# A change to a kernel

A Trainium2 kernel in raw Bass. Each change is traced through the code before it is run; then its result is given, and at the end why.

## The inputs

From the reference program:

~~~python
D_MODEL = 1024
BATCH = 1
SEQ = 512
DEPTH = 2
CTX_LEN = 256
GRID_W = 64
HEAD_DIM = 64
N_MIXERS = 4
GROUP_WIDTH = D_MODEL // N_MIXERS
GROUP_HEADS = GROUP_WIDTH // HEAD_DIM
Q_BLOCK = 128
MLA_NOPE = HEAD_DIM
MLA_ROPE = HEAD_DIM // 2
MLA_V = HEAD_DIM
MLA_KV_RANK = D_MODEL // 8
SWA_KV_HEADS = GROUP_HEADS // 2
SWA_WINDOW = 128
SWA_BLOCK = 128
NA_KH = 8
NA_KW = 16
NA_QB_W = 16
NA_KB_W = NA_QB_W + NA_KW
RET_CHUNK = 128
PEER_HEADS = 8
PEER_NKEYS = 128
PEER_EXPERTS = PEER_NKEYS * PEER_NKEYS
PEER_TOPK = 16
PEER_DKEY = 256
PEER_TOKEN_BLOCK = 128
ADA_CHUNKS = 6
ROPE_BASE = 10000.0
EPS = 1e-6
NEG_INF = -1e30
IN_SPLITS = (
    GROUP_HEADS * (MLA_NOPE + MLA_ROPE),
    MLA_KV_RANK,
    MLA_ROPE,
    GROUP_HEADS * HEAD_DIM,
    SWA_KV_HEADS * HEAD_DIM,
    SWA_KV_HEADS * HEAD_DIM,
    GROUP_WIDTH,
    GROUP_WIDTH,
    GROUP_WIDTH,
    GROUP_WIDTH,
    GROUP_WIDTH,
    GROUP_WIDTH,
    GROUP_WIDTH,
    GROUP_WIDTH,
)
def setup_inputs(seed: int = 0) -> dict:
    key = jax.random.key(seed)
    ks = jax.random.split(key, 26)
    f32 = jnp.float32
    L, D, H = DEPTH, D_MODEL, GROUP_HEADS
    nrm = lambda k, shape, s: jax.random.normal(k, shape, f32) * s
    gain = lambda k, shape: 1.0 + 0.02 * jax.random.normal(k, shape, f32)
    decay0 = jnp.asarray(np.log(2.0 ** (5 + np.arange(H)) - 1.0), f32)
    return {
        "x": nrm(ks[0], (BATCH, SEQ, D), 1.0),
        "c": nrm(ks[1], (BATCH, D), 1.0),
        "ctx": nrm(ks[2], (BATCH, CTX_LEN, D), 1.0),
        "c_ctx": nrm(ks[3], (D,), 1.0),
        "ada_w": nrm(ks[4], (L, D, ADA_CHUNKS * D), 0.5 * D ** -0.5),
        "ada_b": nrm(ks[5], (L, ADA_CHUNKS * D), 0.01),
        "norm_mix_g": gain(ks[6], (L, D)),
        "w_in": nrm(ks[7], (L, D, IN_WIDTH), D ** -0.5),
        "mla_kv_norm_g": gain(ks[8], (L, MLA_KV_RANK)),
        "mla_w_ukv": nrm(ks[9], (L, MLA_KV_RANK, H * (MLA_NOPE + MLA_V)), MLA_KV_RANK ** -0.5),
        "swa_sink": nrm(ks[10], (L, H), 0.5),
        "na_rpb": nrm(ks[11], (L, H, 2 * NA_KH - 1, 2 * NA_KW - 1), 0.1),
        "ret_decay_f": decay0 + nrm(ks[12], (L, H), 0.1),
        "ret_decay_b": decay0 + nrm(ks[13], (L, H), 0.1),
        "ret_gn_f": gain(ks[14], (L, GROUP_WIDTH)),
        "ret_gn_b": gain(ks[15], (L, GROUP_WIDTH)),
        "mix_beta": gain(ks[16], (L, D)),
        "w_out": nrm(ks[17], (L, D, D), D ** -0.5),
        "norm_ffn_g": gain(ks[18], (L, D)),
        "peer_wq": nrm(ks[19], (L, D, PEER_HEADS * PEER_DKEY), D ** -0.5),
        "peer_k1": nrm(ks[20], (L, PEER_NKEYS, PEER_DKEY // 2), (PEER_DKEY // 2) ** -0.5),
        "peer_k2": nrm(ks[21], (L, PEER_NKEYS, PEER_DKEY // 2), (PEER_DKEY // 2) ** -0.5),
        "peer_u": nrm(ks[22], (L, PEER_EXPERTS, D), D ** -0.5),
        "peer_v": nrm(ks[23], (L, PEER_EXPERTS, D), 0.5),
        "final_norm_g": gain(ks[24], (D,)),
    }
def setup_inputs(seed=0):
    import zlib
    import numpy as np
    out = dict(_drawn_inputs(seed))
    spreads = {}
    factors = {'ada_b': 2.798,
     'norm_mix_g': 4.054,
     'mla_kv_norm_g': 8.0,
     'swa_sink': 8.0,
     'na_rpb': 8.0,
     'ret_gn_f': 7.492,
     'ret_gn_b': 7.307,
     'mix_beta': 5.813,
     'norm_ffn_g': 24.704,
     'final_norm_g': 8.216}
    for name, (base, spread) in spreads.items():
        noise = np.random.default_rng([zlib.crc32(name.encode()), seed]).standard_normal(out[name].shape)
        drawn = base * np.exp(spread * noise) if base else spread * noise
        out[name] = jnp.asarray(drawn.astype(out[name].dtype))
    for name, factor in factors.items():
        out[name] = (out[name] * factor).astype(out[name].dtype)
    return out
~~~

## The kernel

This version passes the check below. Parts that the changes do not touch are left out, as marked.

~~~python
from contextlib import ExitStack
import numpy as np
import concourse.bass as bass
from concourse import mybir
F32 = mybir.dt.float32
U32 = mybir.dt.uint32
ALU = mybir.AluOpType
ACT = mybir.ActivationFunctionType
AX = mybir.AxisListType.X
P = 128
D = 1024
KD = D // P
LAYERS = 2
NCTX, NLAT = 256, 512
TILES = (NCTX + NLAT) // P
CT = NCTX // P
TOK = NCTX + NLAT
# ... lines 18 to 26 left out
CH = 512
GROUP_K = 4
WRING = 3
# ... lines 30 to 32 left out
MOD_ORDER = ("mla", "swa", "na")
MOD_PAIRS = {"mla": (0, 1, 3, 4, 6, 7, 9, 10), "swa": (0, 2, 4, 6, 8, 10), "na": (0, 2, 4, 6, 8, 10)}
MOD_KINDS = {"mla": (0, MOD_FIRST, 8), "swa": (1, 0, 6), "na": (1, 6, 6)}
MOD_MOST = 8
MOD_WIDE = 2 * (MOD_MOST - 1)
PH, NKEYS, TOPK = 8, 128, 16
SLOTS = PH * TOPK
# ... lines 40 to 44 left out
HEADS_UPFRONT = 2
# ... lines 46 to 51 left out
AHEAD_TILES = TILES - 1
# ... lines 53 to 55 left out
UVRING = 9
DGRING = 8
BATCH = 2
# ... lines 59 to 123 left out
def first_layer_counts():
    c = {}
    for value, names in (
# ... lines 127 to 148 left out
        (2 * HEADS_UPFRONT + len(AHEAD), "nq nqe"),
        (2 * HEADS_UPFRONT, "ns nse"),
    ):
        for name in names.split():
# ... lines 153 to 160 stand in the diff
def query_done(n_, j):
    if n_:
        return next(q for q in range(REST_PAIRS) if KD * 2 * PH * (q + 1) // REST_PAIRS >= KD * (j + 1))
    return (KD * (j + 1) - 1 - 2 * KD * HEADS_UPFRONT) // BLOCKS_A_PAIR
# ... lines 165 to 178 left out
def rows_early(layer):
    return 3 if groups(layer)[1] else TILES - CT
# ... lines 181 to 183 left out
def nb_(which, layer):
    return 2 * TILES * layer + TILES * which
def width(spans):
    return sum(w for _, w in spans)
def build(nc, a, out):
    ctx = ExitStack()
    with ctx:
# ... lines 191 to 193 left out
        def S(name):
            if name not in sems:
                sems[name] = ctx.enter_context(nc.semaphore(name))
            return sems[name]
        xs = sb("xs", [P, TILES, D])
        hT = sb("hT", [P, KD, TOK])
        yT = sb("yT", [P, KD, TOK])
        wring = sb("wring", [P, WRING, GROUP_K, CH])
        ident = sb("ident", [P, P])
# ... lines 203 to 214 left out
        stat = sb("stat", [P, 4, 8])
        att = sb("att", [P, 6, 32])
        X_WORDS = 101 * 256
        X = sb("X", [P, X_WORDS])
        ps = ctx.enter_context(nc.psum_tensor("ps", [P, 8, 512], F32))
        def view(at, shape, dt=None):
            n = int(np.prod(shape))
            assert at + n <= X_WORDS, (at, shape)
            v = X[:, at:at + n]
            if dt is not None:
                v = v.bitcast(dt)
            if len(shape) == 2:
                v = v.rearrange("p (a b) -> p a b", b=shape[1])
            elif len(shape) == 3:
                v = v.rearrange("p (a b c) -> p a b c", b=shape[1], c=shape[2])
            elif len(shape) == 4:
                v = v.rearrange("p (a b c d) -> p a b c d", b=shape[1], c=shape[2], d=shape[3])
            return v
        K = 256
# ... lines 234 to 244 left out
        ckvT = view(63 * K, [TOK]); kr_cols = ckvT[0:32, :]; ckv = view(66 * K, [TILES, P])
        rq = view(0, [2, TOK]); rk = view(6 * K, [2, TOK]); rkr = view(12 * K, [TILES, GW])
        rv = view(18 * K, [TILES, GW]); gate = view(24 * K, [TILES, 2 * GW])
        qd = view(42 * K, [2, 2, TOK]); dt_ = view(54 * K, [2, HEADS, P]); rtab = view(58 * K, [4, P])
# ... lines 249 to 255 stand in the diff
        krrow = view(69 * K, [TILES, MLA_QK])
        rsm = sb("rsm", [P, 64])
        uvr = view(0, [UVRING, 2 * D])
        qTb = view(72 * K, [2, NLAT]); stage = view(76 * K, [2, NLAT])
        nrow = view(72 * K, [2, D]); spill = view(72 * K, [2, CH])
        scn = view(80 * K, [2, 2, NKEYS])
        tk = view(82 * K, [2, NKEYS]); cand = view(83 * K, [TOPK, TOPK]); cand2 = view(84 * K, [TOPK * TOPK])
        oh = view(85 * K, [TOPK, TOPK]); v12 = view(86 * K, [2, TOPK]); i12 = view(86 * K + 32, [2, TOPK], U32)
        i12f = view(86 * K + 64, [2, TOPK]); pos = view(86 * K + 96, [TOPK], U32); pab = view(86 * K + 112, [2, TOPK], U32)
# ... lines 265 to 274 stand in the diff
        gstage = small[:, 2 * SLOTS:3 * SLOTS]; istage = small[:, 3 * SLOTS:4 * SLOTS].bitcast(U32)
        top = small[:, 4 * SLOTS:5 * SLOTS].rearrange("p (h k) -> p h k", k=TOPK)
        gx = small[:, 5 * SLOTS:7 * SLOTS].rearrange("p (a b) -> p a b", b=SLOTS)
        istage_2 = small[:, 7 * SLOTS:8 * SLOTS].bitcast(U32)
        istages = (istage, istage_2)
        def by_columns(g):
            return wring[:, g % WRING, :, :].rearrange("p a b -> p (a b)").rearrange("p (k n) -> p k n", n=CH // 2)
        counts = first_layer_counts()
        def B(name, layer):
            return counts[name] if layer else 0
        scores_d = nc.dram_tensor("scores", (TILES, P, 2 * PH, NKEYS), F32, kind="Internal").ap()
        ahead_d = nc.dram_tensor("ahead", (len(AHEAD), P, CH), F32, kind="Internal").ap()
        mods = nc.dram_tensor("mods", (LAYERS, 2, 6 * D), F32, kind="Internal").ap()
        block = ctx.enter_context(nc.Block())
        LAST = LAYERS - 1
        first_out = [0, CT]
        @block.sync
        def _(sp):
            sp.dma_start(cE, a["c"]).then_inc(S("c_in"), 16)
            done, halves = [], [0]
            def send(L, w, col, name, count, split):
                for half in range(2):
                    g = len(done)
                    if g >= WRING:
                        sp.wait_ge(S(done[g - WRING][0]), done[g - WRING][1])
                    w3 = w.rearrange("(k p) n -> p k n", p=P)
                    if split:
                        sp.dma_start(wring[:, g % WRING, :, :], w3[:, half * GROUP_K:(half + 1) * GROUP_K, col:col + CH]).then_inc(S(f"w{g % WRING}"), 16)
                    else:
                        c0 = col + half * CH // 2
                        sp.dma_start(by_columns(g), w3[:, :, c0:c0 + CH // 2]).then_inc(S(f"w{g % WRING}"), 16)
                    if split and half == 0:
                        halves[0] += 1
                        done.append(("w_half", halves[0]))
                    elif split:
                        done.append((name, B(name, L) + count))
                    else:
                        done.append((name, B(name, L) + count - (0 if half else 2)))
# ... lines 313 to 315 left out
            sp.dma_start(xs[:, CT:TILES, :], a["x"].rearrange("(t p) d -> p t d", p=P)).then_inc(S("in"), 16)
            sp.dma_start(swam[:, :, :], a["c_swa"].rearrange("p (a b) -> p a b", b=P)).then_inc(S("in"), 16)
            sp.dma_start(ptab[:, :], a["c_pos"]).then_inc(S("in"), 16)
            sp.dma_start(rope16[:, :, :, :, :].rearrange("p a b c d -> p (a b c d)"), a["c_rope16"]).then_inc(S("in"), 16)
            sp.dma_start(rope32[:, :, :, :, :].rearrange("p a b c d -> p (a b c d)"), a["c_rope32"]).then_inc(S("in"), 16)
            sp.dma_start(iota[:, :], a["c_iota"]).then_inc(S("in"), 16)
            for c in range(1, MOD_FIRST):
                send(0, a["ada_w"][0], c * CH, "mpp", c + 1, True)
            for L in range(LAYERS):
                made = TILES - first_out[L]
                stream = [(a["w_in"][L], col, name, count, split) for col, name, count, split in (
                    (C_QCKV, "c0", TILES, True), (C_SWA, "c1", TILES, True), (C_NAQK, "c2", 4, False),
                    (C_NAV_RQ, "c3", 4, False), (C_RKV, "c4", len(made_late(L)), True), (C_GATE, "c5", made if L == 0 else 1, True))]
                after = {}
# ... lines 330 to 337 stand in the diff
                        send(*m)
                    if L and i == 3:
                        sp.wait_ge(S("sd0"), B("sd0", L))
                        sp.wait_ge(S("sd1"), B("sd1", L))
                        sp.wait_ge(S("a_o"), att_base("na", L) // 2)
                        for dst, n0, n1, c0, c1 in ((rkr[:, 0:AHEAD_TILES, :], 0, AHEAD_TILES, 0, GW),
                                                    (rv[:, 0:AHEAD_TILES, :], 0, AHEAD_TILES, GW, 2 * GW),
# ... lines 345 to 350 stand in the diff
                    send(L, a["w_in"][L + 1], C_RKV, "nq", 2 * HEADS_UPFRONT + AHEAD_TILES, True)
                    send(L, a["w_in"][L + 1], C_GATE, "nq", 2 * HEADS_UPFRONT + len(AHEAD), True)
            for t in range(TILES - CT):
                sp.wait_ge(S("fin"), t + 1)
                sp.dma_start(out[t * P:(t + 1) * P, :], xs[:, CT + t, :]).then_inc(S("out"), 16)
            sp.wait_ge(S("out"), 16 * (TILES - CT))
        @block.tensor
        def _(pe):
            wg = [0]
            def take(n=2):
                g = wg[0]
                for i in range(n):
                    pe.wait_ge(S(f"w{(g + i) % WRING}"), 16 * ((g + i) // WRING + 1))
                wg[0] += n
                return g
            def wsl(g, k, c0, c1):
                return wring[:, (g + k // GROUP_K) % WRING, k % GROUP_K, c0:c1]
            def rows_chunk(L, tiles, ready, between=None, ctx_from=0, free=None):
                for half in range(2):
                    g = take(1)
                    order = [(i, kk) for kk in range(GROUP_K) for i in range(len(tiles))]
                    if half:
                        order.sort()
                    for i, kk in order:
                        k, t = half * GROUP_K + kk, tiles[i]
                        if k == 0 and free:
                            free(t)
                        c0 = ctx_from if L == LAST and t < CT else 0
                        m = pe.matmul(ps[:, t, c0:CH], hT_or_y[0][:, k, t * P:(t + 1) * P],
                                      wring[:, g % WRING, kk, c0:CH], start=(k == 0), stop=(k == KD - 1))
                        if k == KD - 1 and t != tiles[-1]:
                            m.then_inc(ready, 1)
                    if half == 0:
                        m.then_inc(S("w_half"), 1)
                        if between:
                            between()
                m.then_inc(ready, 1)
            hT_or_y = [hT]
            for L in range(LAYERS):
# ... lines 390 to 417 left out
                def late_parts(kind, i):
# ... lines 419 to 421 left out
                    at = MOD_WIDE - 2 * i
# ... lines 423 to 519 left out
                def attention(kind):
                    ab = att_base(kind, L)
                    items = attention_items(kind, L)
                    N = len(items)
# ... lines 524 to 532 left out
                    def scores(i):
# ... lines 534 to 538 left out
                        at = 0
                        for first, w in spans:
                            done = 0
# ... lines 542 to 664 left out
                for i in range(n + 1):
# ... lines 666 to 674 left out
                    if i >= 1:
# ... lines 676 to 688 left out
                        m.then_inc(S("ro"), 1)
                    if i >= 4:
                        turn_out(i - 4)
                pe.wait_ge(S("oc"), B("oc", L) + n)
                def last_outputs():
# ... lines 694 to 740 stand in the diff
                def query(group, n_, j, k):
                    c0, N, at = group[0] * P, len(group) * P, later_cols(n_, j)
                    if k == 0:
# ... lines 744 to 751 left out
                    if k == KD - 1:
                        m.then_inc(S("fq"), 1)
# ... lines 754 to 834 left out
        def _(act):
# ... lines 836 to 844 left out
            for L in range(LAYERS):
# ... lines 846 to 848 left out
                if L:
                    act.wait_ge(S("layer"), L)
                def load_bias(c):
                    act.dma_start(adab[0:1, c % 2, :], a["ada_b"][0:1, c * CH:(c + 1) * CH]).then_inc(S(f"ab{c % 2}"), 16)
                def load_late_bias(kind):
                    M, c, n_ = MOD_KINDS[kind]
                    act.dma_start(mod_late[1][0:n_, :], a["ada_b"][M:M + 1, c * CH:(c + n_) * CH].rearrange("o (c n) -> (o c) n", n=CH)).then_inc(S("ab0"), 16)
                def head_rows(c):
                    act.wait_ge(S("mpp"), c + 1)
                    if c >= 2:
                        act.wait_ge(S("mps"), c - 1)
                        load_bias(c)
                    nc.scalar.activation(mrow[:, c % 2, :], ps[:, 6 + c % 2, :], ACT.Copy).then_inc(S("mpc"), 1)
# ... lines 862 to 868 stand in the diff
                    M, c, n_ = MOD_KINDS[kind]
                    act.wait_ge(S("mpp"), B("mpp", M) + c + n_)
                    if b:
                        act.wait_ge(S("bst"), 32 * b)
                    nc.scalar.activation(mod_late[0], ps[:, 6, :], ACT.Copy).then_inc(S("bpc"), 1)
                def late_out(kind):
                    b = MOD_ORDER.index(kind)
                    M, c, n_ = MOD_KINDS[kind]
                    act.wait_ge(S("bps"), b + 1)
                    if b + 1 < len(MOD_ORDER):
                        load_late_bias(MOD_ORDER[b + 1])
                    nc.scalar.activation(mod_late[0][0:2 * MOD_MOST, :], ps[0:2 * MOD_MOST, 6, :], ACT.Copy).then_inc(S("brow"), 1)
# ... lines 881 to 909 stand in the diff
                    act.wait_ge(S("in"), 16 * 7)
                    squares(0, range(TILES))
                    head_rows(2)
                    head_shift(1)
                    head_rows(3)
                def norm(tag, tiles):
                    for i, t in list(enumerate(tiles))[AHEAD_TILES if L else 0:]:
                        act.wait_ge(S("n_ht"), nb_(tag, L) + i + 1)
                        b = 2 * (i % 2)
                        nc.scalar.activation(hT[:, :, t * P:(t + 1) * P],
                                             ps[:, b:b + 2, :].rearrange("p a (k q) -> p (a k) q", q=P), ACT.Copy).then_inc(S("n_hT"), 1)
# ... lines 921 to 970 left out
                def attention(kind):
                    ab = att_base(kind, L)
                    items = attention_items(kind, L)
                    N = len(items)
# ... lines 975 to 1065 left out
                if L < LAST:
                    act.wait_ge(S("bst"), 32 * len(MOD_ORDER))
                for j in range(len(tiles) + 4):
                    if j < len(tiles):
                        act.wait_ge(S("oc"), B("oc", L) + j + 1)
                        if j:
                            act.wait_ge(S("gv"), B("gv", L) + j)
                        nc.scalar.activation(osq, on[:, j % 3, :], ACT.Square).then_inc(S("osq"), 1)
                    if 1 <= j <= len(tiles):
                        act.wait_ge(S("gv"), B("gv", L) + j)
                        nc.scalar.activation(rsm[:, 20:28], rsm[:, 12:20], ACT.Sqrt, scale=1.0 / HD, bias=eps[:, 0:1]).then_inc(S("gr"), 1)
                    if j >= 4:
                        q, t = j - 4, tiles[j - 4]
                        act.wait_ge(S("ryt"), B("ryt", L) + q + 1)
# ... lines 1080 to 1089 stand in the diff
                    nc.scalar.activation(hT[:, :, t * P:(t + 1) * P], ps[:, b:b + 2, :].rearrange("p a (k q) -> p (a k) q", q=P), ACT.Copy).then_inc(S("n_hT"), 1)
                def first_query_out(j):
# ... lines 1092 to 1098 stand in the diff
                    act.wait_ge(S("fq"), B("fq", L) + 2 * PH * n_ + j + 1)
                    if n_ or j >= 2:
                        act.wait_ge(S("fs"), B("fs", L) + 2 * PH * n_ + j - 1)
                    nc.scalar.activation(qTb[:, j % 2, at:N], ps[:, 4 + j % 2, at:N], ACT.Copy).then_inc(S("fqe"), 1)
# ... lines 1103 to 1114 left out
                        act.wait_ge(S(f"istg{before % 2}"), B(f"istg{before % 2}", L) + PH * (before // 2) + hb + 1)
                    act.dma_start(scn[:, h % 2, :, :], scores_d[i + lo, :, 2 * h:2 * h + 2, :]).then_inc(S(f"sl{h % 2}"), 16)
                def exp_head(i, h):
# ... lines 1118 to 1129 stand in the diff
                query_out(first, 0, 2)
                query_out(first, 0, 3)
                for i in range(rows_early(L), len(tiles)):
                    row_out(i)
                exp_head(0, 1)
                if L < LAST:
                    act.wait_ge(S("bst"), 32 * len(MOD_ORDER))
                def load_gate(s):
                    act.dma_start(gtab, mods[L, s:s + 1, 5 * D:6 * D].partition_broadcast(P).rearrange("a b (c d) -> a (b c) d", d=NCTX)).then_inc(S("gt2"), 16)
# ... lines 1139 to 1155 left out
                def expert_gelus(i, ahead):
                    with_rest = rest and i == len(first) - 1
                    for q in range(SLOTS // BATCH):
# ... lines 1159 to 1185 left out
                            act.wait_ge(S("xf"), B("xf", L) + i)
                            for t in range(CT, TILES - 1):
                                last_squares(t)
# ... lines 1189 to 1195 stand in the diff
                                    act.wait_ge(S("n_sq"), nb_(0, L + 1) + t + 1)
                                if q == NEXT_TABLES_AT + 1 + AHEAD_TILES:
                                    nc.scalar.activation(stat[:, 1, t:t + 1], stat[:, 0, t:t + 1], ACT.Sqrt, scale=1.0 / D, bias=eps[:, 0:1]).then_inc(S("n_rt"), 1)
                                if q == next_norm_at(t) + 3:
                                    act.wait_ge(S("n_ht"), nb_(0, L + 1) + t + 1)
                                    b = 4 + 2 * (t % 2)
                                    nc.scalar.activation(hT[:, :, t * P:(t + 1) * P], ps[:, b:b + 2, :].rearrange("p a (k q) -> p (a k) q", q=P), ACT.Copy).then_inc(S("n_hT"), 1)
# ... lines 1203 to 1205 left out
                    act.wait_ge(S("em"), B("em", L) + (SLOTS // BATCH) * (i + 1))
# ... lines 1207 to 1213 left out
        def _(v):
# ... lines 1215 to 1233 left out
            m.then_inc(S("silu"), 1)
            v.wait_ge(S("n_tab"), 16)
            for c in (2, 3):
# ... lines 1237 to 1243 stand in the diff
                v.wait_ge(S("frt"), t - CT + 1)
                link(v.reciprocal(stat[:, 2, t:t + 1], stat[:, 1, t:t + 1]))
                x4 = xs[:, t, :].rearrange("p (a b) -> p a b", b=NCTX)
                v.scalar_tensor_tensor(x4, x4, stat[:, 2, t:t + 1], final_gain, ALU.mult, ALU.mult).then_inc(S("fin"), 1)
            for L in range(LAYERS):
                n = f"_{L}"
                lo = first_out[L]
# ... lines 1251 to 1263 stand in the diff
                        v.wait_ge(S("n_rt"), nb_(tag, L) + i + 1)
# ... lines 1265 to 1272 stand in the diff
                def rope(x1, x2, cos, sin, tmp):
                    v.tensor_tensor(tmp[0], x1, cos, ALU.mult)
                    v.tensor_tensor(tmp[1], x2, sin, ALU.mult)
# ... lines 1276 to 1279 left out
                v.wait_ge(S("n_hT"), nb_(0, L) + TILES)
# ... lines 1281 to 1312 left out
                def attention(kind):
                    ab = att_base(kind, L)
                    items = attention_items(kind, L)
                    N = len(items)
# ... lines 1317 to 1395 left out
                for j in range(n + 3):
# ... lines 1397 to 1417 left out
                    if j >= 3:
# ... lines 1419 to 1424 left out
                        v.tensor_tensor(o, o, rsm[:, 28:36].unsqueeze(2).to_broadcast([P, 8, HD]), ALU.mult).then_inc(S("rm"), 1)
                    if 2 <= j <= n + 1:
                        q = j - 2
# ... lines 1428 to 1448 stand in the diff
                    link.then_max(m)
                    for w in halves:
# ... lines 1451 to 1492 left out
                def scores_in(group, n_, j):
                    N, at = len(group) * P, later_cols(n_, j)
# ... lines 1495 to 1498 left out
                def first_scores_in(j):
                    v.wait_ge(S("ns"), B("ns", L) + j + 1)
                    v.tensor_copy(scn[:, j // 2, j % 2, :], ps[:, 6 + j % 2, 0:P]).then_inc(S("nse"), 1)
                def staged(w):
                    return stage[:, w, 0:P]
                if L < LAST:
                    v.wait_ge(S("bst"), 32 * len(MOD_ORDER))
                v.wait_ge(S("kn"), B("kn", L) + HEADS)
                link(v.tensor_tensor(ident2, ident[:, 0:HD], ident[:, HD:P], ALU.add))
                for h in range(HEADS_UPFRONT):
                    first_scores_in(2 * h)
                    first_scores_in(2 * h + 1)
                    v.wait_ge(S("nse"), B("nse", L) + 2 * h + 2)
# ... lines 1512 to 1519 stand in the diff
                    v.wait_ge(S("em"), B("em", L) + NQ * (i + 1))
                    gj = gjunk.rearrange("p (a b) -> p a b", b=CH)
                    v.tensor_copy(gj[0:HD], ps[0:HD, 0:2, :])
                    v.tensor_copy(gj[HD:P], ps[HD:P, 2:4, :]).then_inc(S("evac"), 1)
                def accumulate(i):
# ... lines 1525 to 1529 left out
                    g4 = gjunk.rearrange("p (a b) -> p a b", b=NCTX)
                    v.tensor_tensor(g4, g4, gtab, ALU.mult).then_inc(S("xa"), 1)
                    v.wait_ge(S("xa"), B("xa", L) + i + 1)
# ... lines 1533 to 1547 stand in the diff
                    for q in range(NQ):
# ... lines 1549 to 1555 stand in the diff
                        s_ = q * BATCH
                        both = slice(s_, s_ + BATCH)
                        v.wait_ge(S("gel"), B("gel", L) + SLOTS * i + s_ + BATCH)
                        v.tensor_tensor(adot[:, both], agel[:, both], gstage[:, both], ALU.mult).then_inc(S("wt"), 1)
# ... lines 1560 to 1562 left out
                        v.tensor_tensor(dgs[:, s_ % DGRING:s_ % DGRING + BATCH, :], ident2.unsqueeze(1).to_broadcast([P, BATCH, HD]),
                                        adot[:, both].unsqueeze(2).to_broadcast([P, BATCH, HD]), ALU.mult).then_inc(S("dg"), 1)
# ... lines 1565 to 1613 left out
                v.sem_inc(S("layer"), 1)
            last_norm(TILES - 1)
        @block.gpsimd
        def _(g):
            for L in range(LAYERS):
# ... lines 1619 to 1655 left out
                for i in range(TILES - lo):
                    g.wait_ge(S("c5e"), B("c5e", L) + i + 1)
                    g.tensor_tensor(gate[:, i + lo, :], gate[:, i + lo, :], gn, ALU.mult).then_inc(S("c5d"), 1)
                g.wait_ge(S("c5d"), B("c5d", L) + TILES - lo)
                for i in range(TILES - lo):
                    o = on[:, i % 3, :]
                    g.wait_ge(S("rm"), B("rm", L) + i + 1)
                    g.tensor_tensor(o, o, gate[:, i + lo, :], ALU.mult).then_inc(S("rg"), 1)
                    g.wait_ge(S("rg"), B("rg", L) + i + 1)
                    g.tensor_tensor(o[:, 0:GW], o[:, 0:GW], o[:, GW:2 * GW], ALU.add).then_inc(S("ry"), 1)
                def gathers(i):
                    for s in range(SLOTS):
                        if s % TOPK == 0:
# ... lines 1669 to 1676 stand in the diff
                            g.sem_inc(S("asked"), 1)
                        g.indirect_dma_start(uvr[:, slot, :], None, a["uv"],
                                             bass.IndirectOffsetOnAxis(ap=istages[i % 2][:, s:s + 1], axis=0)).then_inc(S(f"uv{slot}"), 16)
# ... lines 1680 to 1684 left out
    L = LAYERS
# ... lines 1686 to 1718 left out
~~~

## The check

Each version is built for the chip and then run in the instruction-level simulator with its race detector on. The run must end, and the outputs must be finite and agree with the reference within bounds. A version can fail by a data race, a semaphore race, a deadlock, NaN or inf, wrong values, a read of memory that it has not written, or a refusal by the build. The simulator fills memory that was never written with NaN and refuses most reads of bytes that still belong to an earlier tile.

## Change 1, to the kernel above

~~~diff
--- before.py
+++ after.py
@@ -153,8 +153,10 @@
             c[name] = value
     return c
 def ring_at(layer, i, s):
-    n = SLOTS * (i + TILES * layer) + s
-    return n % UVRING, 16 * (n // UVRING + 1), (n - UVRING) // BATCH + 1
+    m, earlier = SLOTS * i + s, SLOTS * TILES * layer
+    slot = m % UVRING
+    landed = (earlier + UVRING - 1 - slot) // UVRING + m // UVRING + 1
+    return slot, 16 * landed, earlier // BATCH + (m - UVRING) // BATCH + 1
 def groups(layer):
     tiles = list(range((0, CT)[layer], TILES))
     return tiles[:FIRST_GROUP[layer]], tiles[FIRST_GROUP[layer]:]
@@ -249,7 +251,8 @@
         st = view(60 * K, [TILES, 4, P]); qdt = view(72 * K, [2, 2, P])
         kd = view(75 * K, [TILES, 2, GW]); pfb = view(75 * K, [2, 2, HEADS * P])
         on = view(87 * K, [3, 2 * GW]); osq = view(93 * K, [2 * GW]); gn = view(40 * K, [2 * GW])
-        gates = view(0, [2, D]); hrow = view(62 * K, [2, D]); junk = view(70 * K, [D])
+        gates = view(44 * K, [2, D]); hrow = view(62 * K, [2, D]); junk = view(70 * K, [D]); out_junk = view(24 * K, [D])
+        orow = view(40 * K, [2, CH]); late_half = view(64 * K, [GROUP_K, CH])
         mrow = view(87 * K, [2, CH]); adab = view(91 * K, [2, CH])
         ptab = sb("ptab", [P, 2 * P + 8])
         pick_wide = view(84 * K, [2, P]); ones_wide = view(85 * K, [P])
@@ -265,10 +268,23 @@
         pabf = view(86 * K + 144, [2, TOPK]); sel = view(86 * K + 176, [2, TOPK]); gs = view(86 * K + 208, [2, PH])
         mod_late = (yT[:, 6, 0:CH], yT[:, 7, 0:CH])
         h2 = yT[:, :, :].rearrange("p a b -> p (a b)").rearrange("p (t d) -> p t d", d=D)
-        norm_tables = ((h2[:, 0:4, :], h2[:, 4, :]), (view(44 * K, [4, D]), view(16 * K, [D])))
+        mix_rows, mix_gain = h2[:, 0:4, :], h2[:, 4, :]
+        ctx_rows, lat_rows, ffn_gain = view(52 * K, [2, D]), (view(95 * K, [D]), view(60 * K, [D])), view(20 * K, [D])
         small = view(87 * K, [D]); gjunk = view(91 * K, [D])
         ident2 = wukv[:, 0:HD]
         dgs = view(99 * K, [DGRING, HD]); gtab = view(95 * K, [4, NCTX]); final_gain = hT[:, 0:4, 0:NCTX]
+        def table(tag, s, w):
+            if tag == 0:
+                return mix_rows[:, 2 * s + w, :]
+            return lat_rows[w] if s else ctx_rows[:, w, :]
+        def table_gain(tag):
+            return ffn_gain if tag else mix_gain
+        def ffn_row(i, t):
+            return h2[:, t, :] if i else gjunk
+        def out_order(tiles):
+            return [(0, tiles[0]), (1, tiles[0])] + [(c, t) for c in range(2) for t in tiles[1:]]
+        def out_done(L, tiles, c, t):
+            return B("op", L) + out_order(tiles).index((c, t)) + 1
         def dg(rows, s):
             return dgs[rows, s % DGRING, :]
         adot = small[:, 0:SLOTS]; agel = small[:, SLOTS:2 * SLOTS]
@@ -330,8 +346,6 @@
                 if L < LAST:
                     mod = [(M, a["ada_w"][M], c * CH, "mpp", c + 1, True) for M, c in MOD_LATE]
                     after = {1: mod[0:14], 3: mod[14:20]}
-                stream += [(a["w_out"][L], c * CH, "op", (c + 1) * made, True) for c in range(2)]
-                stream += [(a["peer_wq"][L], c * CH, "fq", 4 * (c + 1), False) for c in range(4)]
                 for i, chunk in enumerate(stream):
                     send(L, *chunk)
                     for m in after.get(i, ()):
@@ -345,6 +359,27 @@
                                                     (gate[:, CT:AHEAD_TILES, :], AHEAD_TILES, len(AHEAD), 0, 2 * GW)):
                             sp.dma_start(dst, ahead_d[n0:n1, :, c0:c1].rearrange("t p n -> p t n")).then_inc(S("gt"), 16)
                 lo = first_out[L]
+                w3 = a["w_out"][L].rearrange("(k p) n -> p k n", p=P)
+                for c, half in ((0, 0), (0, 1), (1, 0)):
+                    g = len(done)
+                    sp.wait_ge(S(done[g - WRING][0]), done[g - WRING][1])
+                    sp.dma_start(wring[:, g % WRING, :, :], w3[:, half * GROUP_K:(half + 1) * GROUP_K, c * CH:(c + 1) * CH]).then_inc(S(f"w{g % WRING}"), 16)
+                    if half == 0:
+                        halves[0] += 1
+                        done.append(("w_half", halves[0]))
+                    else:
+                        done.append(("op", B("op", L) + made + 1))
+                sp.wait_ge(S("ro"), B("ro", L) + made)
+                sp.dma_start(late_half, w3[:, GROUP_K:KD, CH:2 * CH]).then_inc(S("w_late"), 16)
+                sp.wait_ge(S("bst"), 32 * len(MOD_ORDER))
+                for s in range(2):
+                    sp.dma_start(gates[:, s, :], mods[L, s:s + 1, 2 * D:3 * D].partition_broadcast(P).rearrange("a b c -> a (b c)")).then_inc(S("gt"), 16)
+                for s in range(2):
+                    for w, c in ((0, 4), (1, 3)):
+                        sp.dma_start(table(1, s, w), mods[L, s:s + 1, c * D:(c + 1) * D].partition_broadcast(P).rearrange("a b c -> a (b c)")).then_inc(S("n_tab"), 16)
+                sp.dma_start(ffn_gain, a["norm_ffn_g"][L:L + 1, :].partition_broadcast(P).rearrange("a b c -> a (b c)")).then_inc(S("n_tab"), 16)
+                for c in range(4):
+                    send(L, a["peer_wq"][L], c * CH, "fq", 4 * (c + 1), False)
                 for c in range(4 if groups(L)[1] else 0):
                     send(L, a["peer_wq"][L], c * CH, "fq", 2 * PH + 4 * (c + 1), False)
                 if L < LAST:
@@ -694,47 +729,75 @@
                     for j in range(n - 3, n):
                         turn_out(j)
                     pe.wait_ge(S("rye"), B("rye", L) + n)
-                hT_or_y[0] = yT
-                rows_chunk(L, tiles, S("op"), last_outputs)
-                rows_chunk(L, tiles, S("op"), free=lambda t: pe.wait_ge(S("og"), B("og", L) + t - lo + 1))
-                hT_or_y[0] = hT
                 first, rest = groups(L)
                 early = rows_early(L)
+                others = tiles[1:]
+                outs = [take(1)]
+                def out_product(t, c, k, bank):
+                    w = wring[:, outs[2 * c + k // GROUP_K] % WRING, k % GROUP_K, :] if 2 * c + k // GROUP_K < 3 else late_half[:, k % GROUP_K, :]
+                    return pe.matmul(ps[:, bank, :], yT[:, k, t * P:(t + 1) * P], w, start=(k == 0), stop=(k == KD - 1))
+                def out_first_half(c):
+                    for k in range(GROUP_K):
+                        for t in others:
+                            if k == 0 and c:
+                                pe.wait_ge(S("og"), out_done(L, tiles, 0, t))
+                            if k == 0 and c == 0 and t == tiles[-1]:
+                                pe.wait_ge(S("og"), out_done(L, tiles, 1, lo))
+                            m = out_product(t, c, k, t)
+                    m.then_inc(S("w_half"), 1)
+                def out_second_half(c):
+                    for t in others:
+                        for k in range(GROUP_K, KD):
+                            m = out_product(t, c, k, t)
+                        m.then_inc(S("op"), 1)
+                pe.wait_ge(S("rye"), B("rye", L) + 1)
+                for c in range(2):
+                    for k in range(KD):
+                        if 2 * c + k // GROUP_K == len(outs) and k % GROUP_K == 0:
+                            if len(outs) < 3:
+                                outs.append(take(1))
+                            else:
+                                pe.wait_ge(S("w_late"), 16 * (L + 1))
+                        m = out_product(lo, c, k, tiles[-1] if c else lo)
+                    m.then_inc(S("op"), 1)
+                last_outputs()
                 def turn_row(i):
                     pe.wait_ge(S("n_h"), nb_(1, L) + i + 1)
                     if i >= 3:
                         pe.wait_ge(S("n_hT"), nb_(1, L) + i - 1)
                     b = 2 * (i % 2) if i else 6
                     for k in range(KD):
-                        m = pe.transpose(ps[:, b + k // 4, (k % 4) * P:(k % 4 + 1) * P], h2[:, tiles[i], k * P:(k + 1) * P], ident[:, :])
+                        m = pe.transpose(ps[:, b + k // 4, (k % 4) * P:(k % 4 + 1) * P], ffn_row(i, tiles[i])[:, k * P:(k + 1) * P], ident[:, :])
                     m.then_inc(S("n_ht"), 1)
                 def first_query(j):
                     if j >= 2:
-                        pe.wait_ge(S("nqe"), B("nqe", L) + j - 1)
+                        pe.wait_ge(S("nse"), B("nse", L) + j - 1)
                     for k in range(KD):
-                        m = pe.matmul(ps[:, 4 + j % 2, 0:P], by_columns(wq_early[j // 2])[:, k, j % 2 * P:(j % 2 + 1) * P],
+                        m = pe.matmul(ps[:, 6 + j % 2, 0:P], by_columns(wq_early[j // 2])[:, k, j % 2 * P:(j % 2 + 1) * P],
                                       hT[:, k, lo * P:(lo + 1) * P], start=(k == 0), stop=(k == KD - 1))
                     m.then_inc(S("nq"), 1)
                 def first_scores(j):
                     pe.wait_ge(S("nqe"), B("nqe", L) + j + 1)
-                    if j >= 2:
-                        pe.wait_ge(S("nse"), B("nse", L) + j - 1)
                     pe.matmul(ps[:, 6 + j % 2, 0:P], qTb[:, j % 2, 0:P], keysT[:, j % 2, :], start=True, stop=True).then_inc(S("ns"), 1)
+                out_first_half(0)
                 turn_row(0)
-                pe.wait_ge(S("og"), B("og", L) + 2 * len(tiles))
+                out_second_half(0)
                 wq_early = [take(1)]
                 pe.wait_ge(S("n_hT"), nb_(1, L) + 1)
                 first_query(0)
                 first_query(1)
                 first_scores(0)
                 first_scores(1)
-                for i in range(1, early):
-                    turn_row(i)
+                out_first_half(1)
                 wq_early.append(take(1))
                 first_query(2)
                 first_query(3)
                 first_scores(2)
                 first_scores(3)
+                out_second_half(1)
+                pe.wait_ge(S("og"), B("og", L) + 2 * len(tiles))
+                for i in range(1, early):
+                    turn_row(i)
                 pe.wait_ge(S("n_hT"), nb_(1, L) + early)
                 pe.wait_ge(S("nqe"), B("nqe", L) + 2 * HEADS_UPFRONT)
                 wq = [None]
@@ -862,7 +925,7 @@
                 def head_shift(c):
                     act.wait_ge(S("mps"), c + 1)
                     for s in range(2):
-                        m = nc.scalar.activation(norm_tables[0][0][:, 2 * s + 1, c * CH:(c + 1) * CH], ps[:, 2 * (c % 2) + s, :], ACT.Copy)
+                        m = nc.scalar.activation(table(0, s, 1)[:, c * CH:(c + 1) * CH], ps[:, 2 * (c % 2) + s, :], ACT.Copy)
                     m.then_inc(S("mtab"), 1)
                 def late_rows(kind):
                     b = MOD_ORDER.index(kind)
@@ -881,29 +944,30 @@
                     act.wait_ge(S("brow"), b + 1)
                     for s in range(2):
                         act.dma_start(mods[M, s, c * CH:(c + n_) * CH].rearrange("(c n) -> c n", n=CH), mod_late[0][MOD_MOST * s:MOD_MOST * s + n_, :]).then_inc(S("bst"), 16)
-                def squares(tag, tiles):
+                def squares(tag, tiles, some=slice(None)):
                     act.wait_ge(S("silu"), 1)
                     if L and not tag:
                         act.wait_ge(S("sd0"), B("sd0", L))
                         act.wait_ge(S("sd1"), B("sd1", L))
-                    for i, t in list(enumerate(tiles))[AHEAD_TILES if L and not tag else 0:]:
+                    for i, t in list(enumerate(tiles))[slice(AHEAD_TILES, None) if L and not tag else some]:
                         if tag:
-                            act.wait_ge(S("xo"), B("xo", L) + len(tiles) + i + 1)
-                        nc.scalar.activation(junk, xs[:, t, :], ACT.Square, accum_out=stat[:, 0, t:t + 1]).then_inc(S("n_sq"), 1)
+                            act.wait_ge(S("xo"), out_done(L, tiles, 1, t))
+                        to = junk
+                        if tag:
+                            to = out_junk if t == lo else ps[:, 6:8, :].rearrange("p a b -> p (a b)")
+                        nc.scalar.activation(to, xs[:, t, :], ACT.Square, accum_out=stat[:, 0, t:t + 1]).then_inc(S("n_sq"), 1)
                         act.wait_ge(S("n_sq"), nb_(tag, L) + i + 1)
                         nc.scalar.activation(stat[:, 1, t:t + 1], stat[:, 0, t:t + 1], ACT.Sqrt, scale=1.0 / D, bias=eps[:, 0:1]).then_inc(S("n_rt"), 1)
-                def load_tables(M, tag):
+                def load_tables(M):
                     act.wait_ge(S("bst"), 32 * (3 if M else 1))
-                    tabs, gain = norm_tables[tag]
                     for s in range(2):
-                        for w, c in ((0, 3 * tag + 1), (1, 3 * tag)):
-                            act.dma_start(tabs[:, 2 * s + w, :], mods[M, s:s + 1, c * D:(c + 1) * D].partition_broadcast(P).rearrange("a b c -> a (b c)")).then_inc(S("n_tab"), 16)
-                    g = a["norm_ffn_g"] if tag else a["norm_mix_g"]
-                    act.dma_start(gain, g[M:M + 1, :].partition_broadcast(P).rearrange("a b c -> a (b c)")).then_inc(S("n_tab"), 16)
+                        for w, c in ((0, 1), (1, 0)):
+                            act.dma_start(table(0, s, w), mods[M, s:s + 1, c * D:(c + 1) * D].partition_broadcast(P).rearrange("a b c -> a (b c)")).then_inc(S("n_tab"), 16)
+                    act.dma_start(mix_gain, a["norm_mix_g"][M:M + 1, :].partition_broadcast(P).rearrange("a b c -> a (b c)")).then_inc(S("n_tab"), 16)
                 if L == 0:
                     load_bias(0)
                     load_bias(1)
-                    act.dma_start(norm_tables[0][1], a["norm_mix_g"][0:1, :].partition_broadcast(P).rearrange("a b c -> a (b c)")).then_inc(S("n_tab"), 16)
+                    act.dma_start(mix_gain, a["norm_mix_g"][0:1, :].partition_broadcast(P).rearrange("a b c -> a (b c)")).then_inc(S("n_tab"), 16)
                     head_rows(0)
                     head_rows(1)
                     head_shift(0)
@@ -1080,10 +1144,7 @@
                         for b in range(2):
                             m = nc.scalar.activation(yT[:, 6 + b, t * P:(t + 1) * P], ps[:, 6 + q % 2, b * P:(b + 1) * P], ACT.Copy, scale=beta[:, 6 + b:7 + b])
                         m.then_inc(S("rye"), 1)
-                for s in range(2):
-                    act.dma_start(gates[:, s, :], mods[L, s:s + 1, 2 * D:3 * D].partition_broadcast(P).rearrange("a b c -> a (b c)")).then_inc(S("gt"), 16)
-                load_tables(L, 1)
-                squares(1, tiles)
+                squares(1, tiles, slice(0, 1))
                 def row_out(i):
                     t, b = tiles[i], 2 * (i % 2) if i else 6
                     act.wait_ge(S("n_ht"), nb_(1, L) + i + 1)
@@ -1092,7 +1153,7 @@
                     act.wait_ge(S("nq"), B("nq", L) + j + 1)
                     if j >= 2:
                         act.wait_ge(S("ns"), B("ns", L) + j - 1)
-                    nc.scalar.activation(qTb[:, j % 2, 0:P], ps[:, 4 + j % 2, 0:P], ACT.Copy).then_inc(S("nqe"), 1)
+                    nc.scalar.activation(qTb[:, j % 2, 0:P], ps[:, 6 + j % 2, 0:P], ACT.Copy).then_inc(S("nqe"), 1)
                 first, rest = groups(L)
                 def query_out(group, n_, j):
                     N, at = len(group) * P, later_cols(n_, j)
@@ -1118,12 +1179,12 @@
                     act.wait_ge(S("gx"), B("gx", L) + PH * i + h + 1)
                     nc.scalar.activation(gx[:, 1, h * TOPK:(h + 1) * TOPK], gx[:, 0, h * TOPK:(h + 1) * TOPK], ACT.Exp).then_inc(S("ge"), 1)
                 row_out(0)
-                first_query_out(0)
-                first_query_out(1)
+                for j in range(2 * HEADS_UPFRONT):
+                    first_query_out(j)
+                act.wait_ge(S("nse"), B("nse", L) + 2 * HEADS_UPFRONT)
+                squares(1, tiles, slice(1, None))
                 for i in range(1, rows_early(L)):
                     row_out(i)
-                first_query_out(2)
-                first_query_out(3)
                 query_out(first, 0, 0)
                 query_out(first, 0, 1)
                 exp_head(0, 0)
@@ -1189,7 +1250,7 @@
                         if not ahead and L < LAST:
                             if q == NEXT_TABLES_AT:
                                 act.wait_ge(S("xf"), B("xf", L) + i)
-                                load_tables(L + 1, 0)
+                                load_tables(L + 1)
                             for t in range(AHEAD_TILES):
                                 if q == NEXT_TABLES_AT + 1 + t:
                                     nc.scalar.activation(ps[:, 4:6, :].rearrange("p a b -> p (a b)"), xs[:, t, :], ACT.Square, accum_out=stat[:, 0, t:t + 1]).then_inc(S("n_sq"), 1)
@@ -1237,7 +1298,7 @@
                 v.wait_ge(S("mps"), c + 1)
                 for s in range(2):
                     at = slice((c - 2) * CH, (c - 1) * CH)
-                    m = v.scalar_tensor_tensor(norm_tables[0][0][:, 2 * s, at], ps[:, 2 * (c % 2) + s, :], 1.0, norm_tables[0][1][:, at], ALU.add, ALU.mult)
+                    m = v.scalar_tensor_tensor(table(0, s, 0)[:, at], ps[:, 2 * (c % 2) + s, :], 1.0, mix_gain[:, at], ALU.add, ALU.mult)
             v.wait_ge(S("mtab"), 2)
             m.then_inc(S("n_scale"), 1)
             def last_norm(t):
@@ -1251,13 +1312,11 @@
                 tiles = list(range(lo, TILES))
                 def scale_tables(M, tag):
                     v.wait_ge(S("n_tab"), 16 * 5 * (2 * M + tag) + 16)
-                    tabs, gain = norm_tables[tag]
                     for s in range(2):
-                        m = v.scalar_tensor_tensor(tabs[:, 2 * s, :], tabs[:, 2 * s, :], 1.0, gain, ALU.add, ALU.mult)
+                        m = v.scalar_tensor_tensor(table(tag, s, 0), table(tag, s, 0), 1.0, table_gain(tag), ALU.add, ALU.mult)
                     m.then_inc(S("n_scale"), 1)
                 def norm(tag, tiles, rows, free, some=None):
                     v.wait_ge(S("n_scale"), 2 * L + tag + 1)
-                    tabs, gain = norm_tables[tag]
                     for i, t in list(enumerate(tiles))[some or slice(None)]:
                         s = 0 if t < CT else 1
                         r = rows(i, t)
@@ -1265,8 +1324,8 @@
                         link(v.reciprocal(stat[:, 2, t:t + 1], stat[:, 1, t:t + 1]))
                         if free and i >= 2:
                             v.wait_ge(S("n_ht"), nb_(tag, L) + i - 1)
-                        link(v.scalar_tensor_tensor(r, xs[:, t, :], stat[:, 2, t:t + 1], tabs[:, 2 * s, :], ALU.mult, ALU.mult))
-                        v.tensor_tensor(r, r, tabs[:, 2 * s + 1, :], ALU.add).then_inc(S("n_h"), 1)
+                        link(v.scalar_tensor_tensor(r, xs[:, t, :], stat[:, 2, t:t + 1], table(tag, s, 0), ALU.mult, ALU.mult))
+                        v.tensor_tensor(r, r, table(tag, s, 1), ALU.add).then_inc(S("n_h"), 1)
                 if L == 0:
                     v.wait_ge(S("in"), 16 * 7)
                 norm(0, range(TILES), lambda i, t: hrow[:, i % 2, :], True, slice(AHEAD_TILES if L else 0, TILES))
@@ -1428,21 +1487,21 @@
                         v.wait_ge(S("osq"), B("osq", L) + q + 1)
                         v.reduce_sum(rsm[:, 12:20], osq.rearrange("p (g e) -> p g e", e=HD), AX).then_inc(S("gv"), 1)
                 scale_tables(L, 1)
-                under = 3 - lo
                 v.wait_ge(S("gt"), B("gt", L) + 32 + (16 * 3 if L else 0))
-                for c in range(2):
-                    for i, t in enumerate(tiles):
-                        v.wait_ge(S("op"), B("op", L) + c * len(tiles) + i + 1)
-                        s = 0 if t < CT else 1
-                        q = c * len(tiles) + i
-                        v.tensor_tensor(hrow[:, q % 2, 0:CH], ps[:, t, :], gates[:, s, c * CH:(c + 1) * CH], ALU.mult).then_inc(S("og"), 1)
-                        v.wait_ge(S("og"), B("og", L) + q + 1)
-                        v.tensor_tensor(xs[:, t, c * CH:(c + 1) * CH], xs[:, t, c * CH:(c + 1) * CH], hrow[:, q % 2, 0:CH], ALU.add).then_inc(S("xo"), 1)
-                        if c and 1 <= i <= under:
-                            v.wait_ge(S("xo"), B("xo", L) + len(tiles) + i)
-                            norm(1, tiles, lambda i, t: h2[:, t, :], False, slice(i - 1, i))
-                v.wait_ge(S("xo"), B("xo", L) + 2 * len(tiles))
-                norm(1, tiles, lambda i, t: h2[:, t, :], False, slice(under, rows_early(L)))
+                order = out_order(tiles)
+                def residual(c, t):
+                    q, s = order.index((c, t)), 0 if t < CT else 1
+                    v.wait_ge(S("op"), B("op", L) + q + 1)
+                    v.tensor_tensor(orow[:, q % 2, :], ps[:, tiles[-1] if (c, t) == (1, lo) else t, :], gates[:, s, c * CH:(c + 1) * CH], ALU.mult).then_inc(S("og"), 1)
+                    v.wait_ge(S("og"), B("og", L) + q + 1)
+                    v.tensor_tensor(xs[:, t, c * CH:(c + 1) * CH], xs[:, t, c * CH:(c + 1) * CH], orow[:, q % 2, :], ALU.add).then_inc(S("xo"), 1)
+                residual(0, lo)
+                residual(1, lo)
+                v.wait_ge(S("ryt"), B("ryt", L) + n)
+                v.wait_ge(S("gv"), B("gv", L) + n)
+                norm(1, tiles, ffn_row, False, slice(0, 1))
+                for t in tiles[1:]:
+                    residual(0, t)
                 def choose_keys(scores, halves):
                     for w in halves:
                         m = v.max(v12[:, w, 0:8], scores(w))
@@ -1512,8 +1571,10 @@
                     choose_keys(lambda w: scn[:, h, w, :], (0, 1))
                     indices(0, h)
                     head_gates_out(h)
-                    if h == 0:
-                        norm(1, tiles, lambda i, t: h2[:, t, :], False, slice(rows_early(L), len(tiles)))
+                for t in tiles[1:]:
+                    residual(1, t)
+                v.wait_ge(S("xo"), B("xo", L) + 2 * len(tiles))
+                norm(1, tiles, ffn_row, False, slice(1, len(tiles)))
                 head_gates_in(0, 0)
                 NQ = SLOTS // BATCH
                 def evacuate(i):
@@ -1533,15 +1594,15 @@
                     v.tensor_tensor(xs[:, t, :], xs[:, t, :], gjunk, ALU.add).then_inc(S("xf"), 1)
                     v.wait_ge(S("xf"), B("xf", L) + i + 1)
                 def next_norm(t):
-                    tabs, s = norm_tables[0][0], 0 if t < CT else 1
+                    s = 0 if t < CT else 1
                     r = nrow[:, t % 2, :]
                     v.wait_ge(S("n_scale"), 2 * (L + 1) + 1)
                     v.wait_ge(S("n_rt"), nb_(0, L + 1) + t + 1)
                     link(v.reciprocal(stat[:, 2, t:t + 1], stat[:, 1, t:t + 1]))
                     if t >= 2:
                         v.wait_ge(S("n_ht"), nb_(0, L + 1) + t - 1)
-                    link(v.scalar_tensor_tensor(r, xs[:, t, :], stat[:, 2, t:t + 1], tabs[:, 2 * s, :], ALU.mult, ALU.mult))
-                    v.tensor_tensor(r, r, tabs[:, 2 * s + 1, :], ALU.add).then_inc(S("n_h"), 1)
+                    link(v.scalar_tensor_tensor(r, xs[:, t, :], stat[:, 2, t:t + 1], table(0, s, 0), ALU.mult, ALU.mult))
+                    v.tensor_tensor(r, r, table(0, s, 1), ALU.add).then_inc(S("n_h"), 1)
                 def tile_body(i, s, ahead, last_one=False):
                     t = i + lo
                     with_rest = rest and i == len(first) - 1
@@ -1549,7 +1610,7 @@
                         for s_ in range(q * BATCH, (q + 1) * BATCH):
                             slot, landed, _ = ring_at(L, i, s_)
                             v.wait_ge(S(f"uv{slot}"), landed)
-                            v.tensor_tensor_reduce(uvr[:, slot, 0:D], h2[:, t, :], uvr[:, slot, 0:D], 1.0, 0.0, ALU.mult, ALU.add,
+                            v.tensor_tensor_reduce(uvr[:, slot, 0:D], ffn_row(i, t), uvr[:, slot, 0:D], 1.0, 0.0, ALU.mult, ALU.add,
                                                    adot[:, s_:s_ + 1]).then_inc(S("dot"), 1)
                         if i and q == 0:
                             evacuate(i - 1)
@@ -1669,8 +1730,8 @@
                             g.wait_ge(S(f"istg{i % 2}"), B(f"istg{i % 2}", L) + PH * (i // 2) + s // TOPK + 1)
                             g.sem_inc(S("asked"), 1)
                         slot, _, used = ring_at(L, i, s)
-                        if L < LAST and i == 0 and s == 5:
-                            g.wait_ge(S("n_h"), nb_(1, L) + TILES)
+                        if i == 0 and s == 5:
+                            g.wait_ge(S("n_h"), nb_(1, L) + TILES - lo)
                             g.sem_inc(S("asked"), 1)
                         if i or s >= UVRING:
                             g.wait_ge(S("em"), used)
~~~

### Trace

1. The hunks in order.
 - `ring_at`: restarts the slot number at 0 in layer 1 and rewrites `landed` and `used`.
 - Views: `gates` 44K-52K, `out_junk` 24K-28K, `orow` 40K-44K, `late_half` 64K-72K, `ctx_rows` 52K-60K, `lat_rows` 95K-99K and 60K-64K, `ffn_gain` 20K-24K. Row 0 of the FFN input goes to `gjunk`, 91K-95K.
 - sync: three `w_out` halves in `wring`, the fourth in `late_half` (`w_late`). Gates and FFN tables move here from ACT (`gt`, `n_tab`).
 - PE: tile `lo` goes through both column halves first (banks `lo` and 5), then the others; first queries move to banks 6/7.
 - ACT: squares split; the later ones write banks 6:8.
 - DVE: `residual` in the new order, norm of row 0 early, the others after the first heads.
 - Pool: the `n_h` wait at `s == 5` now holds in both layers.

2. Ring arithmetic. Layer 0 makes 128·6 = 768 gathers. For slot 0 in layer 1, earlier uses are (768+8-0)//9 = 86 (n = 0,9,…,765); slot 3 gives 773//9 = 85 (3,…,759). Both are right, and `m // 9 + 1` adds the current use. `used` adds 768//2 = 384, layer 0's whole `em` count; for s = 9 it is 385, the batch with s = 0,1. Slots 0..8 are 8K each from 0, so s < 5 covers 0-40K and slot 5 starts at 40K.

3. Do gathers overwrite live tables? Slot 2 (16K-24K) covers `ffn_gain` and slot 3 covers `out_junk`. The first gather waits on `istg0`, which follows head 0's indices on DVE, hence after `scale_tables` and the norm of row 0. That norm awaited `n_rt`, raised after ACT's square into `out_junk`. Slots 5-8 hold `orow`, `gates`, tables and `late_half`; they wait for `n_h` at 12 (L=0: 6+6) or 22 (L=1: 18+4). The last norms follow `v.wait_ge(S("xo"), ... 2 * len(tiles))`, so all output products and residuals are past. No overlap in time.

4. Do the moved loads hit live retention data? `qd` 42K-54K, `dt_`, `rtab`, `st` 60K-72K and `rv` 18K-24K lie under them. sync waits `ro >= made`, the count of all retention output products, before any of these DMAs. `gate` (24K-36K) under `out_junk`: the ACT square follows every `ryt`, which follows Pool's gate product. `gn` (40K-42K) under `orow`: `op` for `lo` needs `rye >= 1`, hence `ry`, which Pool issues after `c5d` for all tiles. The inner retention lines are left out; the printed counts order these reads.

5. `gjunk` at 91K-95K covers `on[2]` (91K-93K) and `osq` (93K-95K). Before the row 0 norm, `v.wait_ge(S("ryt"), ... + n)` and the `gv` wait close exactly these. Later readers are `turn_row(0)` and tile 0's dots. The next write is `evacuate(0)`, called at `i and q == 0`, and it first waits for `em` at `NQ * (i + 1)`, which PE reaches only behind `dg` for all of tile 0's dots. Rows i >= 1 go to `h2`, which is `yT`; all `xo` implies all `op`, so its matmul readers are past.

6. `lat_rows[0]` and `gtab` share 95K-99K. Does `load_gate` arrive early? ACT first performs `row_out` for every tile, and each waits `n_ht`, hence `n_h`, so the norms have read the rows. `load_gate` stands after those loops.

7. The weight ring. Sends g0, g1, g2 are c0h0, c0h1, c1h0; PE takes three, then the query slots.
 - g3 replaces g0 after `w_half` from `out_first_half(0)`.
 - g4 replaces g1 after `op` at made+1: order is (0,lo),(1,lo), then the other made-1 tiles at c=0, so made+1 is the end of `out_second_half(0)`.
 - g5 replaces g2 after the second `w_half`.
 The lo products read these slots earlier in PE order. `w_late` waits 16·(L+1), one DMA a layer. Take and send orders agree.

8. PSUM. (1,lo) goes to bank 5; tile 5's c=0 product waits `og >= out_done(1, lo)` = 2. Other c=1 products wait `og` for (0,t). Banks 6/7: `last_outputs` ends at `rye` n, then `turn_row(0)`; the first query waits `n_hT`, its score waits `nqe`, and query 2 waits `nse >= 1`, query 3 `nse >= 2`. The removed `nse` wait in `first_scores` is thus taken earlier by `first_query`. ACT squares into 6:8 only after `nse` reaches 4. `turn_row(1)` (banks 2/3) waits all `og`; bank pairs recur with the `n_hT` wait. The Trainium skill on PSUM makes any two engines in one bank and quadrant an error; these waits separate them per bank.

9. Can the engines deadlock? PE's lo products need `rye >= 1` and `late_half`; sync needs only `ro`, earlier ring releases and `bst`. `turn_out(0)` is issued at i = 4 (n = 6 or 4), before the wait. DVE residuals of lo need `op` 1 and 2. DVE then waits `ryt` n, given by `last_outputs`, which needs nothing from those residuals. Its norm needs the ACT square, reached after the ACT loop. Then DVE takes c=0 residuals, PE queries, DVE heads 0 and 1 (needing `ns` 4; `out_first_half(1)` needs only c=0 `og`), c=1 residuals, ACT's remaining squares, norms, turns. ACT reaches `exp_head` after its early rows; `head_gates_in` stands after the norms. The printed chain has no cycle. Bodies of `head_gates_out` are left out.

10. Semaphore sharing. `n_tab` now comes from two queues. Layer 0: 16 + 5·16 = 96 = 80+16. ACT's five for layer 1 follow `xf`; layer 1's five on sync follow `ro` of layer 1, after DVE used the earlier ones. `gt` in layer 1: 48 from the saved rows, then 32; DVE waits for 32+80. Could gates fill the count for a reader of the saved `gate`? `ro` needs `rkr` and `rv`, whose loads share the count; the reader waits are left out, so this stays a small doubt. The DMA page of the Trainium skill warns that two DMAs in flight on one semaphore make an intermediate count ambiguous; the final total is full here.

11. `yT[6:8]` for lo is read while ACT writes other columns: disjoint bytes, and `rye >= 1` covers lo. The row 0 norm reads `xs` after the `n_rt` that followed `xo` = 2. The extra `asked` increment in layer 1 has no printed waiter; the rest is out of sight.

12. Weighing: no fault follows from the printed lines. The riskiest access is row 0 written to `gjunk` over `on[2]` and `osq`, closed by `v.wait_ge(S("ryt"), B("ryt", L) + n)` and its `gv` neighbour. Remaining risk is in unseen retention readers and the shared `gt` and `asked` counts. The forecast is a pass.

Verdict before the run: it passes the check (chance of passing: 77 in 100).

### Result

The version passed the check. It also gave the right result on a Trainium2 chip.

## Why change 1 passed

A near version failed with a data race:

~~~text
RaceCondition: Single-core race (core 0)
READ(X) without proper synchronization with prior op WRITE(X) that updates uv6 to 1376, but this READ only waited on uv6 >= 1360. The prior op is SDMA packets on SWDGE queue 0 (qPoolDynamic) engines 0,1,2,3,4,5,6,7,8,9,10,11,12,13,14,15 (#795 on engine 0).
Prior Instruction I-33383 :  PL DMACopy out=[dt.float32@X_set+12288:[[25856, 128], [1, 2048]]] in=[dt.float32@in_uv_dram_set:[[2048, 32768], [1, 2048]], dt.uint32@X_set+22659:[[25856, 128], [1, 1]], R[Pool_last_index_33381]] queue=qPoolDynamic mode=Copy oob_is_err=True cce_op=AluOpType.bypass single_packet=False ant_dge_precooked=False  update:S[uv6]+=16
[cut]
~~~

From that version to this one:

~~~diff
--- before.py
+++ after.py
@@ -154,6 +154,8 @@
     return c
 def ring_at(layer, i, s):
-    n = SLOTS * (i + TILES * layer) + s
-    return n % UVRING, 16 * (n // UVRING + 1), (n - UVRING) // BATCH + 1
+    m, earlier = SLOTS * i + s, SLOTS * TILES * layer
+    slot = m % UVRING
+    landed = (earlier + UVRING - 1 - slot) // UVRING + m // UVRING + 1
+    return slot, 16 * landed, earlier // BATCH + (m - UVRING) // BATCH + 1
 def groups(layer):
     tiles = list(range((0, CT)[layer], TILES))
~~~

The easiest place to break is the first gathers of layer 1, which run before the Pool wait `g.wait_ge(S("n_h"), nb_(1, L) + TILES - lo)` at `s == 5`. They are held only by head 0's `istg0`, while DVE still has the `residual(1, t)` calls and the later norms ahead of it.

With `slot = m % UVRING`, s = 0..4 go to slots 0..4, which end at 40K. `orow`, `gates`, `ctx_rows`, `lat_rows[1]` and `late_half` lie in 40K-72K, slots 5 to 8, behind the wait.

The near version used `n % UVRING`. 128·6 = 768 and 768 % 9 = 3, so s = 0..4 of layer 1 went to slots 3..7, or 24K-64K. The message's write starts at word 12288 = 48K, slot 6, which is s = 3 (n = 771). Layer 0 uses slot 6 85 times, 16·85 = 1360; the racing write is the 86th, 1376. The reader is cut from the message. It is likely `residual(1, t)` reading `gates[:, 1, :]`, 48K-52K: every layer 1 tile takes s = 1.

The rule comes from the code and the message: a gather may reuse bytes that another engine reads only behind a wait that covers the last such read. The new `landed` keeps the counts: 85 earlier uses for slot 6, and the current one added.

The trace in hindsight. The forecast was right. Steps 2 and 3 decided it: restarted slots put s < 5 in 0-40K, and slots 5 to 8 wait for `n_h` at 12 or 22. The recount agrees: 776//9 = 86, 773//9 = 85, 384 + 1 = 385. The trace did not work out that the old numbering began layer 1 at slot 3, and named `gjunk` as the riskiest access instead. Steps 4, 9 and 10 rested partly on left-out lines: retention readers, `head_gates_out` and the `gt` readers. The pass settles these for the simulator run, and the chip run gave the right result.

To carry over. When buffers are placed under a ring that is guarded by a wait at a fixed trip number, work out which slot that trip has in every layer. If the uses per layer are not a multiple of the ring size, a running count shifts the slots that lie before the wait.
